# A change to a kernel

A Trainium2 kernel in raw Bass. Each change is traced through the code before it is run; then its result is given, and at the end why.

## The inputs

From the reference program:

~~~python
D_MODEL = 1024
BATCH = 1
SEQ = 256
DEPTH = 1
CHUNK = 64
PLE_DIM = 256
BRANCH_WIDTH = D_MODEL // 2
N_BRANCH = 4
SG_BLOCK = 128
SG_GROUPS = 4
SG_WIDTH = BRANCH_WIDTH
GLA_HEADS = 4
GLA_DK = 64
GLA_DV = BRANCH_WIDTH // GLA_HEADS
GLA_RANK = 16
GLA_TAU = 16.0
ATT_HEADS = 8
ATT_HD = BRANCH_WIDTH // ATT_HEADS
ATT_BAND = 9
MAX_REL = 256
REL_TABLE = CHUNK + MAX_REL
CONV_WIDTH = BRANCH_WIDTH
CONV_K = 31
D_FF = 4 * D_MODEL
EPS = 1e-6
NEG_INF = -1e30
IN_SPLITS = (SG_WIDTH, SG_WIDTH,
             GLA_HEADS * GLA_DK, GLA_HEADS * GLA_DK, GLA_HEADS * GLA_DV, GLA_HEADS * GLA_DV, GLA_RANK,
             ATT_HEADS * ATT_HD, ATT_HEADS * ATT_HD, ATT_HEADS * ATT_HD,
             CONV_WIDTH, CONV_WIDTH)
IN_COLS = 2 * SG_WIDTH + 2 * GLA_HEADS * GLA_DK + 2 * GLA_HEADS * GLA_DV + GLA_RANK + 3 * ATT_HEADS * ATT_HD + 2 * CONV_WIDTH
M_HEADS = 4
M_HEAD_DIM = 128
M_WIDTH = M_HEADS * M_HEAD_DIM
M_CONV = 4
M_CHUNK = 64
A_HEADS = 8
A_HEAD_DIM = 64
N_MOD = 6
def setup_inputs(seed=0):
    out = dict(first_inputs(seed))
    for name, value in second_inputs(seed + 1).items():
        if name != "x":
            out[name + "_2"] = value
    return out
def setup_inputs(seed=0):
    import zlib
    import numpy as np
    out = dict(_drawn_inputs(seed))
    spreads = {}
    factors = {'sg_ln_g': 4.262,
     'sg_ln_b': 8.0,
     'gla_b_a': 4.42,
     'gla_norm_g': 3.788,
     'conv_dw_b': 4.11,
     'conv_ln_g': 3.356,
     'conv_ln_b': 8.0,
     'b_gate': 8.0,
     'norm3_g': 8.0,
     'b_ple_gate': 8.0,
     'ada_b_2': 2.75,
     'norm1_g_2': 8.0,
     'norm2_g_2': 8.0,
     'normf_g_2': 26.611,
     'conv_b_2': 175.21,
     'm_norm_g_2': 31.552}
    for name, (base, spread) in spreads.items():
        noise = np.random.default_rng([zlib.crc32(name.encode()), seed]).standard_normal(out[name].shape)
        drawn = base * np.exp(spread * noise) if base else spread * noise
        out[name] = jnp.asarray(drawn.astype(out[name].dtype))
    for name, factor in factors.items():
        out[name] = (out[name] * factor).astype(out[name].dtype)
    return out
~~~

## The kernel

This version passes the check below. Parts that the changes do not touch are left out, as marked.

~~~python
from contextlib import ExitStack
import numpy as np
import concourse.bass as bass
from concourse import mybir
F32 = mybir.dt.float32
F32R = mybir.dt.float32r
I32 = mybir.dt.int32
ALU = mybir.AluOpType
ACT = mybir.ActivationFunctionType
AXX = mybir.AxisListType.X
D = 1024
T = 256
KD = 8
SLAB = 8
# ... lines 15 to 59 left out
    f("w_down_2", (0,), 0, 8, NF2)
    return p
NAMES = (["v", "gv", "gk", "cg", "ca", "ga", "u", "gq", "gr", "aq", "ak", "av",
# ... lines 63 to 69 stand in the diff
def main_banks():
    out, n = {}, 0
    for name, (kind, w, lead, c0, m, K) in zip(NAMES, plan()):
# ... lines 73 to 88 left out
    off, at = {}, 0
# ... lines 90 to 119 left out
def slab_ends():
    out, u = {}, 0
    for name, (kind, w, lead, c0, m, K) in zip(NAMES, plan()):
# ... lines 123 to 128 left out
            u += m // 128 * K
            if u % SLAB == 0:
                out[name, 0] = out[name, 1] = u // SLAB - 1
    return out
ADA = [66, 68, 70, 72, 74, 77, 79, 81] + [97 + i * 13 // 10 for i in range(40)]
SUMS = [ADA[8 * b + 7] + 2 for b in range(6)]
TURNS = [186, 188, 190, 192]
STEPS = {
    "r1": ([3], [4], [3, 5]),
    "xa": ([], [5, 6, 7, 8, 9], [5, 6, 7, 8]),
    "sg": ([14, 14], [8, 11, 12, 15, 16, 22, 24, 25, 26], [9, 23, 24]),
    "gla": ([19, 26, 28, 30, 32, 33, 34, 39], [20, 22, 24, 27, 29, 31, 36, 38, 41, 43],
            [20, 21, 22, 26, 33, 34, 37, 39, 42]),
# ... lines 142 to 144 left out
    "conv": ([73, 78], [*(n for n in range(18, 70) if n not in (36, 41, 63, 64)), 72, 75, 76, 79, 80, 81, 82, 83],
             [73, 75, 78, 79, 80, 81, 82]),
    "trig": ([], [98, 100, 102, 104, 106, 108], [104, 110]),
# ... lines 148 to 156 stand in the diff
    "mlstm": ([191, 193, 195, 197, 199, 203, 206, 208, 209, 211],
              [188, 192, 194, 198, 201, 202, 204, 204, 207, 210, 213, 213, 214],
              [192, 195, 197, 199, 202, 206, 208, 209, 211, 213]),
# ... lines 160 to 166 stand in the diff
    "zfin": ([], [236, 237, 238], [236, 237]),
}
WARM = 10
TAPS = [3] * 13 + [4] * 2 + [5] * 3 + [3, 2] + [1] * 10 + [2] * 7 + [3] * 11
class Signal:
    def __init__(self, h):
        self.h, self.n, self.value, self.fixed = h, 0, {}, False
    def up(self, *name, by=1):
        self.n += by
        for each in (name if isinstance(name[0], tuple) else (name,)):
            self.value[each] = self.n
        return self.h, by
    def at(self, *name):
        return self.h, self.value[name] if self.fixed else 0
# ... lines 181 to 185 left out
    def wait_ge(self, h, value):
        if self.seen.get(h.name, 0) < value:
            self.seen[h.name] = value
            self.engine.wait_ge(h, value)
# ... lines 190 to 194 left out
def build(nc, A, out):
# ... lines 196 to 199 left out
    EVENTS, ENDS = events(), slab_ends()
    steps = [{}, {}, {}]
    for name, after in STEPS.items():
        for of, each in zip(steps, after if isinstance(after, tuple) else (after,) * 3):
# ... lines 204 to 211 left out
    with ctx:
        def sb(name, shape, dt=F32, c=ctx):
            return c.enter_context(nc.sbuf_tensor(name, shape, dt))
        every = []
        def signals(names):
            of = [Signal(ctx.enter_context(nc.semaphore(name))) for name in names.split()]
# ... lines 218 to 227 left out
        H = sb("H", [128, KD, T])
# ... lines 229 to 236 left out
        nrm = sb("nrm", [128, 5 * T])
        acc, aw, std = nrm[:, 0:T], nrm[:, T:2 * T], nrm[:, 2 * T:3 * T]
        rbc, rbc2 = nrm[:, 3 * T:4 * T], nrm[:, 4 * T:5 * T]
        hv = [t512[i][:, j * T:(j + 1) * T] for i in range(2) for j in range(2)]
        banks = [ctx.enter_context(nc.psum_tensor(f"bank{i}", [128, 512], F32)) for i in range(8)]
# ... lines 242 to 248 left out
        merged = s1("merged", [128, 8, T])
# ... lines 250 to 254 left out
        Zhi, Zlo = (Yhi[1], Yhi[2]), (Ylo[1], Ylo[2])
# ... lines 256 to 283 left out
        ple = s2("ple", [128, 8, T])
# ... lines 285 to 300 left out
        mpad = s3("mpad", [128, 8, 3 + T])
# ... lines 302 to 307 left out
        a8 = s3("a8", [128, 8, T])
# ... lines 309 to 327 left out
        a8r = (a8r0, a8r1)
# ... lines 329 to 337 left out
        def col(name, i=0, p=slice(0, 128)):
            return cols[p, COFF[name] + i:COFF[name] + i + 1]
# ... lines 340 to 344 left out
        half = lambda j: slice(j * T, (j + 1) * T)
# ... lines 346 to 353 left out
        hi, lo_v, mm, drained_s, drained_v = signals("hi lo_v mm drained_s drained_v")
        sq, added, summed, root, rstd = signals("sq added summed root rstd")
# ... lines 356 to 363 left out
        emb_s, emb_v, emb_m = signals("emb_s emb_v emb_m")
# ... lines 365 to 369 left out
        gate_s, merge_v, merge_s = signals("gate_s merge_v merge_s")
        res_v, trig_v, trig_s = signals("res_v trig_v trig_s")
        ada_v, ada_s, ada_pe, red_v, mod_v, mod_s = signals("ada_v ada_s ada_pe red_v mod_v mod_s")
        r2_v, aw_v, aw_pe, aw_s, rb_v = signals("r2_v aw_v aw_pe aw_s rb_v")
        shift_s, shift_v, mqk_v, mqk_s = signals("shift_s shift_v mqk_v mqk_s")
        fin_v, fin_s, ifg_v, ifg_s, ifg_pe = signals("fin_v fin_s ifg_v ifg_s ifg_pe")
        ml_v, ml_s, ml_pe, rope_v = signals("ml_v ml_s ml_pe rope_v")
        turn_in = signals("turn0 turn1")
# ... lines 378 to 383 left out
        main = {of: banks[n] for of, n in main_banks().items()}
        def drained(name, p):
            return (drained_s if drained_s.has(name, p) else drained_v).at(name, p)
        def sync_program(sp):
            w = Waiting(sp)
            def load_slab(s):
# ... lines 390 to 392 left out
                sp.dma_start(raw[:, s % NRAW, :], A["stream"][s]).then_inc(*raw_in[s % NRAW].up(s, by=16))
            def fetch(n):
                if n < 48:
                    if n >= 3:
                        w.wait_ge(*ada_v.at(n - 3))
                    else:
                        w.wait_ge(*gla_s.at("hi", 3))
                        w.wait_ge(*gla_v.at("lo", 3))
                        w.wait_ge(*gla_pe.at("o", 1))
                    sp.dma_start(araw[:, n % 3, :], A["ada"][n % 8, :, (n // 8) * 1024:(n // 8) * 1024 + 1024]
                                 ).then_inc(*ar_in[n % 3].up(n, by=16))
            def ada():
                fetch(0)
                fetch(1)
                for n in range(48):
                    fetch(n + 2)
                    yield
            def rope():
                for p in range(4):
                    w.wait_ge(*drained("aqk", p))
                    if p >= 2:
                        w.wait_ge(*rope_v.at("done", p - 2))
                    for q in range(4):
                        to, of = slice(32 * q, 32 * q + 32), slice(32 * (q ^ 1), 32 * (q ^ 1) + 32)
                        sp.dma_start(a8r[p % 2][to, :, :], a8[of, 2 * p:2 * p + 2, :]
                                     ).then_inc(*turn_in[p % 2].up(p, by=16))
                    yield
            tasks = {"ada": ada(), "rope": rope()}
            for s in range(4):
                load_slab(s)
            sp.dma_start(cols[:, 8:NCOL], A["cols"][:, 8:NCOL]).then_inc(*cols_in.up("in", by=16))
            load_slab(4)
            load_slab(5)
            sp.dma_start(mats[:, :], A["mats"]).then_inc(*mats_in.up("in", by=16))
            load_slab(6)
            for name in NAMES:
                if name == "gq":
                    sp.dma_start(TB[:, :, :], A["TB"]).then_inc(*tb_in.up("in", by=16))
                if name == "ff1":
                    w.wait_ge(*mm.at("wo", 3))
                    sp.dma_start(posi, A["pos"]).then_inc(*pos_in.up("in", by=16))
                    sp.dma_start(pT, A["pT"]).then_inc(*pT_in.up("in", by=16))
                if name == "mq0":
                    w.wait_ge(*mm.at("pg", 3))
# ... lines 437 to 455 left out
        def tensor_program(pe):
# ... lines 457 to 548 left out
            def att():
# ... lines 550 to 565 left out
                for hp in range(4):
                    for hf in range(2):
                        b, sp = banks[6 + hf], pbuf[hf][0]
# ... lines 569 to 665 left out
            def att2():
# ... lines 667 to 679 left out
                for hp in range(4):
                    for hf in range(2):
                        b, sp = banks[5 + hf], pbuf2[hf][0]
# ... lines 683 to 707 left out
            tasks = {"r1": r1(), "r4": r4(), "conv": conv(), "sg": sg(), "gla": gla(), "att": att(), "sums": sums(), "r2": r2(),
                     "A": normed(), "ifg": ifg_task(), "mlstm": mlstm(), "att2": att2()}
            def ready(name, k):
# ... lines 711 to 714 left out
                if name == "br0":
                    w.wait_ge(*sg_s.at("hi", k // 2))
                    w.wait_ge(*sg_v.at("lo", k // 2))
                    return Yhi[0][:, k, :], Ylo[0][:, k, :]
                if name == "br1":
                    w.wait_ge(*gla_s.at("hi", k))
                    w.wait_ge(*gla_v.at("lo", k))
                    return Yhi[2][:, k, :], Ylo[2][:, k, :]
                if name == "br3":
                    w.wait_ge(*conv_s.at("hi", k))
                    w.wait_ge(*conv_v.at("lo", k))
                    return Yhi[0][:, k, :], Ylo[0][:, k, :]
                if name == "br2":
                    w.wait_ge(*att_s.at("hi", k))
# ... lines 729 to 736 stand in the diff
                    w.wait_ge(*ga_s.at(of, k))
                    w.wait_ge(*ga_v.at(of, k))
                    return Ahi[:, k, :], Alo[:, k, :]
# ... lines 740 to 742 left out
                    return Fhi[:, k, :], Flo[:, k, :]
                if name == "ple":
# ... lines 745 to 751 stand in the diff
                    w.wait_ge(*shift_v.at("pg", T + 1))
                    return hib[:, k, :], lob[:, k, :]
                if name == "pa":
                    w.wait_ge(*att2_s.at("hi", k))
                    w.wait_ge(*att2_v.at("lo", k))
                    return Yahi[:, k, :], Yalo[:, k, :]
                if name == "pm":
                    w.wait_ge(*ml_s.at("hi", k))
                    w.wait_ge(*ml_v.at("lo", k))
                    return Ymhi[:, k, :], Ymlo[:, k, :]
                if name == "wo2":
                    w.wait_ge(*merge2_s.at(k // 2))
                    w.wait_ge(*merge2_v.at("lo", k // 2))
                    return Mhi[:, k, :], Mlo[:, k, :]
                if name in ("zg0", "zu0"):
                    w.wait_ge(*ah_s.at("wo2", k))
                    w.wait_ge(*ah_v.at("wo2", k))
                    w.wait_ge(*shift_s.at("wo2", T + 1))
                    w.wait_ge(*shift_v.at("wo2", T + 1))
# ... lines 771 to 773 left out
                    w.wait_ge(*xu_v.at(k // 2))
                    return Uhi[:, k, :], Ulo[:, k, :]
# ... lines 776 to 782 stand in the diff
                    w.wait_ge(*xa_s.at(k))
                    w.wait_ge(*xa_v.at(k))
                return Ahi[:, k, :], Alo[:, k, :]
            u, held = 0, []
            def bank(name, p):
                if (name, p) in ASIDE:
                    return banks[ASIDE[name, p]]
                if len(held) >= 3:
                    w.wait_ge(*drained(*held[-3]))
# ... lines 792 to 806 left out
            def first_product(name):
                nonlocal u
                _, _, _, _, m, K = PLAN[name]
                bs = [bank(name, tt) for tt in range(2)]
                ts = [slice(tt * 128, (tt + 1) * 128) for tt in range(2)]
                for k in range(K):
# ... lines 813 to 825 left out
                    for tt in range(2):
                        i = pe.matmul(bs[tt][:, 0:m], xh[:, ts[tt]], wl, start=False, stop=k == K - 1)
                        of = [(name, tt)] * (k == K - 1) + [("slab", u // SLAB - 1)] * (tt == 1 and u % SLAB == 0)
# ... lines 829 to 836 left out
            for name in NAMES[1:]:
                kind, _, _, _, m, K = PLAN[name]
                if kind == "T":
                    bs = [bank(name, tt) for tt in range(2)]
                    for k in range(K):
                        xh, xl = ready(name, k)
                        wh, wl = weights(m // 128)
                        for tt in range(2):
                            o, ts, last = bs[tt][:, 0:m], slice(tt * 128, (tt + 1) * 128), k == K - 1
# ... lines 846 to 848 left out
                            of = [(name, tt)] * last + [("slab", u // SLAB - 1)] * (tt == 1 and u % SLAB == 0)
                            if of:
                                i.then_inc(*mm.up(*of))
# ... lines 852 to 854 left out
                wide = name in WIDE
                for p in range(-(-m // 2)):
# ... lines 857 to 865 stand in the diff
                        os = [b[:, half(j)] for j in range(2)]
                    for k in range(K):
                        xh, xl = ready(name, k)
                        for j in range(nt):
# ... lines 870 to 876 left out
                            of = [(name, p)] * last + [("slab", u // SLAB - 1)] * (u % SLAB == 0)
                            if of:
                                i.then_inc(*mm.up(*of))
# ... lines 880 to 896 left out
        def vector_program(v):
# ... lines 898 to 1001 left out
            def sg():
# ... lines 1003 to 1019 left out
                for gp in range(2):
                    w.wait_ge(*sg_pe.at(gp))
                    for n in range(2):
                        bv = banks[(4, 7)[gp]][:, :].rearrange("p (g n i) -> p g n i", g=2, n=2)[:, :, n, :]
                        ov = o[gp].rearrange("p (g n i) -> p g n i", g=2, n=2)[:, :, n, :]
                        bias = bc1[:, 1280 + gp * 256:1280 + gp * 256 + 256].rearrange("p (g i) -> p g i", g=2)
                        v.tensor_tensor(ov, bv, bias, ALU.add).then_inc(*sg_v.up("add", gp, n))
# ... lines 1027 to 1233 left out
            def xb():
# ... lines 1235 to 1240 left out
            def normed():
                w.wait_ge(*sq.at("A", 1))
                v.tensor_tensor(t512[0][:, :], t512[0][:, :], t512[1][:, :], ALU.add).then_inc(*added.up("A", 1))
                yield
                for p in (2, 3):
                    w.wait_ge(*added.at("A", p - 1))
                    w.wait_ge(*sq.at("A", p))
                    v.tensor_tensor(t512[0][:, :], t512[0][:, :], t512[1][:, :], ALU.add).then_inc(*added.up("A", p))
# ... lines 1249 to 1251 left out
            def final():
                w.wait_ge(*rstd.at("A"))
                for k in range(8):
                    v.scalar_tensor_tensor(out=H[:, k, :], in0=H[:, k, :], scalar=col("fg", k), in1=rbc,
                                           op0=ALU.mult, op1=ALU.mult).then_inc(*res_v.up("fin", k))
                    if k % 2:
                        yield
            def emb():
                for p in range(4):
                    ahead("pg", p, lambda k: modg[:, k:k + 1], hib, lob)
                    weighted(p)
                    yield
# ... lines 1264 to 1270 stand in the diff
                            y, o = mpad[:, ct, c:c + T], mqk[:, ct, :]
                            if c == 0:
                                v.tensor_scalar(o, y, col("c2w", 4 * ct), col("c2b", ct), ALU.mult, ALU.add
                                                ).then_inc(*mqk_v.up(p, c, j))
                            else:
                                w.wait_ge(*mqk_v.at(p, c - 1, j))
                                v.scalar_tensor_tensor(out=o, in0=y, scalar=col("c2w", 4 * ct + c), in1=o,
# ... lines 1278 to 1298 left out
            def mlstm():
# ... lines 1300 to 1312 left out
                for hp in range(2):
# ... lines 1314 to 1388 left out
                    for i in HF:
                        h = 2 * hp + i
                        w.wait_ge(*ml_s.at("hi", h))
                        v.tensor_tensor(Ymlo[:, h, :], hsc[:, i, 1, :], Ymhi[:, h, :].bitcast(F32), ALU.subtract
                                        ).then_inc(*ml_v.up("lo", h))
                    yield
            def rope():
                for p in range(4):
                    a, r = a8[:, 2 * p:2 * p + 2, :], a8r[p % 2]
                    w.wait_ge(*trig_s.at("cos"))
                    w.wait_ge(*turn_in[p % 2].at(p))
                    for j in range(2):
                        i = v.tensor_tensor(r[:, j, :], r[:, j, :], sinT[:, :], ALU.mult)
                    i.then_inc(*rope_v.up("m", p))
                    for j in range(2):
                        i = v.tensor_tensor(a8[:, 2 * p + j, :], a8[:, 2 * p + j, :], cosT[:, :], ALU.mult)
                    i.then_inc(*rope_v.up("c", p))
                    w.wait_ge(*rope_v.at("c", p))
# ... lines 1407 to 1415 stand in the diff
                     "r2": r2(), "xb": xb(), "A": normed(), "emb": emb(), "final": final(), "mconv": mconv(), "ifg": ifg_task(), "mlstm": mlstm(),
                     "rope": rope(), "att2": att2(), "x4": x4()}
            def scaled_low(k, g, hi_, lo_, tile=None):
                return v.scalar_tensor_tensor(out=lo_[:, k, 0:T], in0=H[:, k if tile is None else tile, :], scalar=g,
                                              in1=hi_[:, k, 0:T].bitcast(F32), op0=ALU.mult, op1=ALU.subtract)
            def gain(tag, p, of):
                w.wait_ge(*(drained_v if tag == "wo" else res_v).at(tag, p))
                for k in (2 * p, 2 * p + 1):
                    w.wait_ge(*ga_s.at(tag, k))
                    scaled_low(k, col(of, k), Ahi, Alo).then_inc(*ga_v.up((tag, k)))
            def ahead(tag, p, g, hi_, lo_):
                w.wait_ge(*(drained_v if tag == "wo2" else res_v).at(tag, p))
# ... lines 1428 to 1444 left out
            def gate_pair(name, p, b):
                g, mg = gates[:, 2 * p:2 * p + 2, :], merged[:, 2 * p:2 * p + 2, :]
                w.wait_ge(*gate_s.at(name[2], p // 2))
                if name == "br0":
# ... lines 1449 to 1474 stand in the diff
                for j in range(2):
                    v.tensor_tensor(sg_[:, 0, half(j)], bs[j][:, 0:T], rbc, ALU.mult)
                for j in range(2):
                    i = v.tensor_copy(shb[:, j:j + 1], bs[j][:, T:T + 1])
                i.then_inc(*drained_v.up(("zg0", 0)))
            def fin_zu():
                fin_zg()
                w.wait_ge(*mm.at("zu0", 0))
                w.wait_ge(*x4_v.at(7))
                bs, t = [main["zu0", 0], banks[5]], t512[1]
                for j in range(2):
                    v.tensor_tensor(t[:, half(j)], bs[j][:, 0:T], rbc, ALU.mult)
                for j in range(2):
                    i = v.tensor_copy(shb[:, 2 + j:3 + j], bs[j][:, T:T + 1])
                i.then_inc(*drained_v.up(("zu0", 0)))
# ... lines 1490 to 1503 left out
            def after_pair(name, p, b):
# ... lines 1505 to 1521 left out
                elif name == "ff1":
                    for q in ((p - 1, p) if p == 15 else (p - 1,)):
                        if q >= 0:
                            w.wait_ge(*xf_s.at(q))
                            v.tensor_tensor(flat(Flo, q), t512[1 - q % 2][:, :], flat(Fhi, q).bitcast(F32),
                                            ALU.subtract).then_inc(*xf_v.up(q))
                elif name == "ff2":
                    w.wait_ge(*mm.at(name, p))
                    w.wait_ge(*r2_v.at("sq"))
                    for j in range(2):
                        i = v.tensor_tensor(ftmp[:, half(j)], b[:, half(j)], rbc2, ALU.mult)
                    i.then_inc(*drained_v.up((name, p)))
                    w.wait_ge(*drained_v.at(name, p))
                    v.tensor_tensor(H[:, pair, :], H[:, pair, :], ftmp[:, :].rearrange("p (j t) -> p j t", j=2), ALU.add
                                    ).then_inc(*res_v.up(name, p))
                    gain("ff2", p, "n3g")
                    add_squares("r3", p, t512[0])
                elif name == "pg":
                    t = araw[:, p % 3, 0:512]
# ... lines 1541 to 1556 stand in the diff
                elif name == "mv":
                    w.wait_ge(*mm.at(name, p))
                    w.wait_ge(*bc2_in.at("in"))
                    v.tensor_tensor(mv[:, p, :], b[:, :], bc2[:, :], ALU.add).then_inc(*drained_v.up((name, p)))
                elif name == "pm":
                    w.wait_ge(*mm.at(name, p))
                    w.wait_ge(*gab_s.at(p // 2))
                    v.tensor_tensor(mg2[:, pair, :], pairv(b), gab[:, pair, :], ALU.mult
                                    ).then_inc(*drained_v.up((name, p)))
                elif name == "pa":
                    g, mg = gab[:, 8 + 2 * p:10 + 2 * p, :], mg2[:, pair, :]
                    w.wait_ge(*mm.at(name, p))
                    w.wait_ge(*gab_s.at(2 + p // 2))
                    v.tensor_tensor(g, pairv(b), g, ALU.mult).then_inc(*drained_v.up((name, p)))
                    w.wait_ge(*drained_v.at(name, p))
                    v.tensor_tensor(mg, mg, g, ALU.add).then_inc(*merge2_v.up(p))
# ... lines 1573 to 1604 left out
                    v.tensor_tensor(Blo[:, :, :], pT, Bhi[:, :, :].bitcast(F32), ALU.subtract).then_inc(*emb_v.up("lo"))
# ... lines 1606 to 1623 left out
            for q in range(2):
                first_low(q)
                c = slice(q * 512, q * 512 + 512)
                w.wait_ge(*hi.at("half", q))
                v.tensor_tensor(wlo[:, 0, c], raw[:, 0, c], whi[:, 0, c].bitcast(F32), ALU.subtract
                                ).then_inc(*lo_v.up(("half", q), (q - 1,)))
# ... lines 1630 to 1636 left out
            v.tensor_tensor(scr[:, 0:512], scr[:, 0:512], scr[:, 512:1024], ALU.add).then_inc(*added.up("r1", 2))
            w.wait_ge(*added.at("r1", 2))
            v.tensor_tensor(t512[0][:, :], t512[0][:, :], scr[:, 0:512], ALU.add).then_inc(*added.up("r1", 3))
# ... lines 1640 to 1646 stand in the diff
                    if n == int(n) and n >= 1:
                        low_part(int(n) + 3)
                    for task in v_steps.get(n, ()):
                        if task in tasks:
                            next(tasks[task], None)
                after(name)
        def scalar_program(a):
            w = Waiting(a)
            highs = set()
            def high_part(s):
# ... lines 1657 to 1660 left out
                if s >= NHL:
                    w.wait_ge(*mm.at("slab", s - NHL))
# ... lines 1663 to 1758 left out
            def exps(hp, buf, st, v_, s_):
                for hf in range(2):
                    w.wait_ge(*v_.at("n", hp, hf))
                    for j, x, y in TT:
                        i = a.activation(buf[hf][0][:, x:y], buf[hf][0][:, x:y], ACT.Exp,
                                         bias=st[:, 8 * hf + 2 + j:8 * hf + 3 + j],
# ... lines 1765 to 1817 left out
            def xb():
# ... lines 1819 to 1821 left out
            def emb():
# ... lines 1823 to 1832 left out
            def normed():
                w.wait_ge(*xb_v.at(7))
                square("A", 0, t512[0][:, :])
                square("A", 1, t512[1][:, :])
                yield
                for p in (2, 3):
                    w.wait_ge(*added.at("A", p - 1))
                    square("A", p, t512[1][:, :])
                    yield
                w.wait_ge(*rb_v.at("rb"))
                square_root("A", 7)
                yield
            def mconv():
                for p in range(4):
                    w.wait_ge(*mqk_v.at(p, 3, 1))
                    m = mqk[:, 2 * p:2 * p + 2, :]
                    a.activation(m, m, ACT.Silu).then_inc(*mqk_s.up(p))
                    yield
            def ifg_task():
# ... lines 1852 to 1857 left out
                a.activation(lf[:, :, :], lf[:, :, :], ACT.Ln, bias=1.0).then_inc(*ifg_s.up("ln"))
                yield
            def mlstm():
                for hp in range(2):
# ... lines 1862 to 1870 left out
                    for i in range(2):
                        w.wait_ge(*ml_pe.at("t", hp, i))
                        a.activation(Wt[:, i, :], banks[3 + i][:, 0:384], ACT.Copy).then_inc(*ml_s.up("p", hp, i))
                    yield
                    for i in range(2):
                        w.wait_ge(*ml_pe.at("h", hp, i))
                        a.activation(hsc[:, i, 0, :], banks[3 + i][:, 0:T], ACT.Square).then_inc(*ml_s.up("q", hp, i))
                    yield
                    for i in range(2):
                        w.wait_ge(*ml_pe.at("n", hp, i))
                        a.activation(hsc[:, i, 0, :], banks[3 + i][:, 0:T], ACT.Sqrt, scale=1.0 / 128, bias=col("eps")
                                     ).then_inc(*ml_s.up("root", hp, i))
                    yield
                    for i in range(2):
                        h = 2 * hp + i
                        w.wait_ge(*ml_v.at("y", h))
# ... lines 1887 to 1899 stand in the diff
                    g = sg_[:, 0, half(j)]
                    i = a.activation(g, g, ACT.Silu, bias=shb[:, j:j + 1])
# ... lines 1902 to 1904 left out
                a.activation(flat(Uhi, 0), sg_[:, 0, :], ACT.Copy).then_inc(*xu_s.up(0))
                yield
            tasks = {"mfin": mfin(), "zfin": zfin(), "r1": r1(), "xa": xa(), "conv": conv(), "sg": sg(), "gla": gla(), "att": att(), "trig": trig(), "ada": ada(),
                     "r2": r2(), "xb": xb(), "A": normed(), "emb": emb(), "mconv": mconv(), "ifg": ifg_task(), "mlstm": mlstm(),
                     "att2": att2(), "x4": x4()}
            def gain(tag, p, of):
                w.wait_ge(*(drained_v if tag == "wo" else res_v).at(tag, p))
# ... lines 1912 to 1920 stand in the diff
                    a.activation(hi_[:, :, c], src, ACT.Copy).then_inc(*shift_s.up(tag, c))
            def biased(name, p, b, dst, bias):
                w.wait_ge(*mm.at(name, p))
                for j in range(2):
                    i = a.activation(dst[:, 2 * p + j, :], b[:, half(j)], ACT.Identity, bias=col(bias[0], bias[1] + j))
                i.then_inc(*drained_s.up((name, p)))
            def copied(name, p, b, dst, f, **kw):
                w.wait_ge(*mm.at(name, p))
                a.activation(dst, b, f, **kw).then_inc(*drained_s.up((name, p)))
            def rows(name, p, dst, f):
                w.wait_ge(*rstd.at("r1c"))
                w.wait_ge(*mm.at(name, p))
                a.activation(dst, main[name, p][:, 0:PLAN[name][4]], f, scale=stat[:, 10 + p:11 + p]
                             ).then_inc(*drained_s.up((name, p)))
            def after_pair(name, p, b):
# ... lines 1936 to 1948 left out
                elif name == "aq":
                    copied(name, p, b[:, :], aq[:, pair, :], ACT.Copy, scale=0.125)
                elif name == "ak":
                    copied(name, p, b[:, :], ak[:, pair, :], ACT.Copy)
                elif name == "av":
                    copied(name, p, b[:, :], av[:, p, :], ACT.Copy)
                elif name[:2] == "gt":
                    if name != "gt0":
                        before = NAMES[NAMES.index(name) - 1]
                        w.wait_ge(*(drained_v.at("br0", p) if before == "br0" else merge_v.at(before, p)))
# ... lines 1959 to 1964 stand in the diff
                    gain("wo", p, "n2g")
                    if p:
                        w.wait_ge(*added.at("r2", p - 1))
                    square("r2", p, t512[0][:, :])
                elif name == "ff1":
# ... lines 1970 to 1975 left out
                    w.wait_ge(*drained_s.at(name, p))
                    a.activation(t[:, :], t[:, :], ACT.Square).then_inc(*xf_s.up("sq", p))
                    w.wait_ge(*xf_s.at("sq", p))
                    a.activation(flat(Fhi, p), t[:, :], ACT.Copy).then_inc(*xf_s.up(p))
# ... lines 1980 to 1984 left out
                elif name == "ple":
                    w.wait_ge(*emb_v.at("lo"))
# ... lines 1987 to 1996 stand in the diff
                        a.activation(spare, ones[:, 0:1], ACT.Sqrt)
                elif (name, p) == ("mq0", 0):
                    w.wait_ge(*rstd.at("r3"))
# ... lines 2000 to 2011 stand in the diff
                    biased(name, p, b, a8, ("baqk", 2 * p))
                elif name == "av2":
                    copied(name, p, b[:, :], av2[:, p, :], ACT.Copy)
# ... lines 2015 to 2018 left out
                elif name == "pa":
                    w.wait_ge(*merge2_v.at(p))
                    a.activation(Mhi[:, pair, :], mg2[:, pair, :], ACT.Copy).then_inc(*merge2_s.up(p))
                elif name == "wo2":
# ... lines 2023 to 2142 left out
def _arrays(x):
# ... lines 2144 to 2196 left out
    half = 32
# ... lines 2198 to 2237 left out
def kernel(**inputs):
# ... lines 2239 to 2242 left out
    A = {n: nc.dram_tensor("in_" + n, a.shape, mybir.dt.from_np(a.dtype), kind="ExternalInput").ap()
# ... lines 2244 to 2249 left out
~~~

## The check

Each version is built for the chip and then run in the instruction-level simulator with its race detector on. The run must end, and the outputs must be finite and agree with the reference within bounds. A version can fail by a data race, a semaphore race, a deadlock, NaN or inf, wrong values, a read of memory that it has not written, or a refusal by the build. The simulator fills memory that was never written with NaN and refuses most reads of bytes that still belong to an earlier tile.

## Change 1, to the kernel above

~~~diff
--- before.py
+++ after.py
@@ -63,7 +63,7 @@
           "gt0", "br0", "gt1", "br1", "gt2", "br2", "gt3", "br3", "wo", "ff1", "ff2", "ple", "pg",
           "mq0", "mq1", "mif", "mv", "aqk", "av2", "mo", "gab", "pm", "pa", "wo2"]
          + [f"{a}{j}" for j in range(NF2 // 2) for a in ("zg", "zu")] + ["dn"])
-WIDE = ("mq0", "zg0", "zu0")
+WIDE = ("mq0", "mq1", "zg0", "zu0")
 UNNORMED = ("v", "gv", "gk")
 AFTER_VECTOR = ("br3", "wo", "ff2", "pa", "wo2", "dn") + tuple(f"zu{j}" for j in range(1, NF2 // 2))
 ASIDE = {("gv", 1): 4}
@@ -148,9 +148,9 @@
     "ada": ([], ADA, [58]),
     "sums": (SUMS, [n + 1 for n in SUMS] + [SUMS[5] + 3], []),
     "r2": ([98], [96, 100, 101], [98]),
-    "xb": ([], [173, 173, 174, 174, 174], [173, 173, 174, 174]),
+    "xb": ([], [175, 176, 177, 178, 178], [175, 176, 177, 178]),
     "emb": ([], [165, 167, 169], [165, 167, 169]),
-    "A": ([183], [177, 178, 181, 186], [175, 178, 180, 184]),
+    "A": ([184], [180, 181, 183, 186], [179, 181, 183, 185]),
     "final": ([], [202, 206, 210, 214], []),
     "ifg": ([180, 186], [181, 185, 187], [182, 183]),
     "rope": ([], [189, 191, 192, 195], []),
@@ -160,7 +160,7 @@
     "att2": ([193, 198, 199, 200, 204, 205, 206, 210, 211, 212, 216, 218],
              [194, 196, 200, 201, 202, 206, 207, 208, 212, 213, 214, 219],
              [194, 198, 200, 200, 204, 206, 206, 210, 212, 212, 216, 218]),
-    "mfin": ([], [175], [175]),
+    "mfin": ([], [173, 174, 177, 179], [174, 175, 177, 179]),
     "mconv": ([], [*range(177, 189)], [180, 183, 186, 189]),
     "r4": ([232.5], [], []),
     "x4": ([], [234, 235, 235, 235, 235], [234, 235, 235, 235]),
@@ -729,8 +729,9 @@
                     w.wait_ge(*att_v.at("lo", k))
                     return Yhi[1][:, k, :], Ylo[1][:, k, :]
                 if name == "wo":
-                    w.wait_ge(*merge_s.at(k // 2))
-                    w.wait_ge(*merge_v.at("lo", k // 2))
+                    of = (3, k - 6) if k >= 6 else (k // 2,)
+                    w.wait_ge(*merge_s.at(*of))
+                    w.wait_ge(*merge_v.at("lo", *of))
                     return Zhi[k // 4][:, k % 4, :], Zlo[k // 4][:, k % 4, :]
                 if name in ("ff1", "pg"):
                     of = {"ff1": "wo", "pg": "ff2"}[name]
@@ -745,7 +746,7 @@
                     w.wait_ge(*emb_s.at("hi"))
                     w.wait_ge(*emb_v.at("lo"))
                     return Bhi[:, k, :], Blo[:, k, :]
-                if name == "mq0":
+                if name in ("mq0", "mq1"):
                     w.wait_ge(*ah_s.at("pg", k))
                     w.wait_ge(*ah_v.at("pg", k))
                     w.wait_ge(*shift_s.at("pg", T + 1))
@@ -776,7 +777,7 @@
                 if name[0] == "z":
                     w.wait_ge(*x4_s.at(k))
                     w.wait_ge(*x4_v.at(k))
-                elif NAMES.index(name) > NAMES.index("mq0"):
+                elif NAMES.index(name) > NAMES.index("mq1"):
                     w.wait_ge(*xb_s.at(k))
                     w.wait_ge(*xb_v.at(k))
                 else:
@@ -857,9 +858,10 @@
                     nt = min(2, m - 2 * p)
                     b = bank(name, p)
                     if wide:
-                        second = 5 if (name, p) in (("mq0", 1), ("zu0", 0)) else 4
+                        second = 5 if (name, p) in (("mq0", 1), ("mq1", 1), ("zu0", 0)) else 4
                         os = [b[:, 0:T + 2], banks[second][:, 0:T + 2]]
-                        w.wait_ge(*(red_v.at(5) if name == "mq0" else ml_s.at("root", 1, 1)))
+                        w.wait_ge(*(red_v.at(5) if name == "mq0" else drained_v.at("mq0", p) if name == "mq1"
+                                    else ml_s.at("root", 1, 1)))
                         if name == "zu0":
                             w.wait_ge(*att2_s.at("p", 3, 0))
                     else:
@@ -1264,7 +1266,7 @@
             def mconv():
                 w.wait_ge(*mpad_g.at("set"))
                 for p in range(4):
-                    w.wait_ge(*(fin_s.at(p) if p < 2 else drained("mq1", p - 2)))
+                    w.wait_ge(*fin_s.at(p))
                     for c in range(4):
                         for j in range(2):
                             ct = 2 * p + j
@@ -1407,9 +1409,9 @@
                     v.tensor_tensor(a, a, r[:, :, :], ALU.add).then_inc(*rope_v.up("done", p))
                     yield
             def mfin():
-                fin_b(0)
-                fin_b(1)
-                yield
+                for p in range(4):
+                    fin_b(p)
+                    yield
             def zfin():
                 yield from fin_zu()
             tasks = {"mfin": mfin(), "zfin": zfin(), "r1": r1(), "xa": xa(), "conv": conv(), "sg": sg(), "gla": gla(), "att": att(), "trig": trig(), "ada": ada(), "sums": sums(),
@@ -1449,26 +1451,36 @@
                     v.tensor_tensor(mg, pairv(b), g, ALU.mult).then_inc(*drained_v.up((name, p)))
                     return
                 v.tensor_tensor(g, pairv(b), g, ALU.mult).then_inc(*drained_v.up((name, p)))
+                if (name, p) == ("br3", 3):
+                    low_z(2)
+                    w.wait_ge(*drained_v.at(name, p))
+                    for j in range(2):
+                        v.tensor_tensor(mg[:, j, :], mg[:, j, :], g[:, j, :], ALU.add).then_inc(*merge_v.up(name, p, j))
+                    for j in range(2):
+                        w.wait_ge(*merge_s.at(p, j))
+                        v.tensor_tensor(Zlo[1][:, 2 + j, :], merged[:, 6 + j, :], Zhi[1][:, 2 + j, :].bitcast(F32),
+                                        ALU.subtract).then_inc(*merge_v.up("lo", p, j))
+                    return
                 w.wait_ge(*drained_v.at(name, p))
                 v.tensor_tensor(mg, mg, g, ALU.add).then_inc(*merge_v.up(name, p))
-                if name == "br3":
-                    for q in ((p - 1, p) if p == 3 else (p - 1,)):
-                        if q >= 0:
-                            at = slice(2 * (q % 2), 2 * (q % 2) + 2)
-                            w.wait_ge(*merge_s.at(q))
-                            v.tensor_tensor(Zlo[q // 2][:, at, :], merged[:, 2 * q:2 * q + 2, :],
-                                            Zhi[q // 2][:, at, :].bitcast(F32), ALU.subtract
-                                            ).then_inc(*merge_v.up("lo", q))
+                if name == "br3" and p:
+                    low_z(p - 1)
+            def low_z(q):
+                at = slice(2 * (q % 2), 2 * (q % 2) + 2)
+                w.wait_ge(*merge_s.at(q))
+                v.tensor_tensor(Zlo[q // 2][:, at, :], merged[:, 2 * q:2 * q + 2, :],
+                                Zhi[q // 2][:, at, :].bitcast(F32), ALU.subtract).then_inc(*merge_v.up("lo", q))
             def fin_b(p):
-                w.wait_ge(*mm.at("mq0", p))
-                bs = [main["mq0", p], banks[4 + p]]
+                of = ("mq0", p) if p < 2 else ("mq1", p - 2)
+                w.wait_ge(*mm.at(*of))
+                bs = [main[of], banks[4 + p % 2]]
                 for j in range(2):
                     v.tensor_tensor(mpad[:, 2 * p + j, 3:3 + T], bs[j][:, 0:T], rbc2, ALU.mult
                                     ).then_inc(*fin_v.up("m", p, j))
                 for j in range(2):
                     i = v.tensor_tensor(shb[:, 2 * p + j:2 * p + j + 1], bs[j][:, T:T + 1], col("bmqk", 2 * p + j),
                                         ALU.add)
-                i.then_inc(*drained_v.up(("mq0", p)))
+                i.then_inc(*drained_v.up(of))
             def fin_zg():
                 w.wait_ge(*mm.at("zg0", 0))
                 bs = [main["zg0", 0], banks[4]]
@@ -1541,16 +1553,25 @@
                     w.wait_ge(*mm.at(name, p))
                     w.wait_ge(*rstd.at("r3"))
                     for j in range(2):
-                        i = v.tensor_tensor(t[:, half(j)], b[:, half(j)], rbc, ALU.mult)
-                    i.then_inc(*drained_v.up((name, p)))
+                        v.tensor_tensor(t[:, half(j)], b[:, half(j)], rbc, ALU.mult
+                                        ).then_inc(*drained_v.up((name, p, j), (name, p)))
                     low_part(ENDS[name, p] + 3)
+                    if p == 3:
+                        for j in range(2):
+                            w.wait_ge(*emb_s.at("pg", p, j))
+                            v.tensor_tensor(ple[:, 6 + j, :], ple[:, 6 + j, :], t[:, half(j)], ALU.mult
+                                            ).then_inc(*emb_m.up(p, j))
+                        for j in range(2):
+                            w.wait_ge(*emb_m.at(p, j))
+                            v.tensor_tensor(H[:, 6 + j, :], H[:, 6 + j, :], ple[:, 6 + j, :], ALU.add
+                                            ).then_inc(*res_v.up((name, p, j), (name, p)))
+                        next(tasks["emb"])
+                        return
                     w.wait_ge(*emb_s.at("pg", p))
                     v.tensor_tensor(ple[:, pair, :], ple[:, pair, :], t.rearrange("p (j t) -> p j t", j=2), ALU.mult
                                     ).then_inc(*emb_m.up(p))
                     w.wait_ge(*emb_m.at(p))
                     v.tensor_tensor(H[:, pair, :], H[:, pair, :], ple[:, pair, :], ALU.add).then_inc(*res_v.up(name, p))
-                    if p == 3:
-                        next(tasks["emb"])
                 elif (name, p) == ("mq0", 0):
                     w.wait_ge(*aw_s.at("root"))
                     v.reciprocal(rbc2, std).then_inc(*rb_v.up("rb"))
@@ -1640,7 +1661,7 @@
             for name in NAMES:
                 for what, n in EVENTS[name]:
                     if what == "pair":
-                        if (name, n) in ENDS and ENDS[name, n] >= 1 and name != "pg":
+                        if (name, n) in ENDS and ENDS[name, n] >= 1 and name != "pg" and (name, n) != ("br3", 3):
                             low_part(ENDS[name, n] + 3)
                         after_pair(name, n, main[name, n])
                         continue
@@ -1887,13 +1908,13 @@
                         a.activation(Ymhi[:, h, :], hsc[:, i, 1, :], ACT.Copy).then_inc(*ml_s.up("hi", h))
                     yield
             def mfin():
-                for p in range(2):
-                    w.wait_ge(*drained_v.at("mq0", p))
+                for p in range(4):
+                    w.wait_ge(*(drained_v.at("mq0", p) if p < 2 else drained_v.at("mq1", p - 2)))
                     for j in range(2):
                         m = mpad[:, 2 * p + j, 3:3 + T]
                         i = a.activation(m, m, ACT.Identity, bias=shb[:, 2 * p + j:2 * p + j + 1])
                     i.then_inc(*fin_s.up(p))
-                yield
+                    yield
             def zfin():
                 w.wait_ge(*drained_v.at("zg0", 0))
                 for j in range(2):
@@ -1912,9 +1933,12 @@
                 for k in (2 * p, 2 * p + 1):
                     a.activation(Ahi[:, k, :], H[:, k, :], ACT.Copy, scale=col(of, k)).then_inc(*ga_s.up((tag, k)))
             def ahead(tag, p, g, hi_):
-                w.wait_ge(*(drained_v if tag == "wo2" else res_v).at(tag, p))
                 w.wait_ge(*mod_v.at("gg"))
+                if (tag, p) != ("pg", 3):
+                    w.wait_ge(*(drained_v if tag == "wo2" else res_v).at(tag, p))
                 for k in (2 * p, 2 * p + 1):
+                    if (tag, p) == ("pg", 3):
+                        w.wait_ge(*res_v.at(tag, p, k - 6))
                     a.activation(hi_[:, k, 0:T], H[:, k, :], ACT.Copy, scale=g(k)).then_inc(*ah_s.up((tag, k)))
             def shift(tag, src, hi_):
                 for c in (T, T + 1):
@@ -1959,6 +1983,11 @@
                     biased(name, p, b, gates, ("bgate", 8 * int(name[2]) + 2 * p))
                 elif name == "br3":
                     q = slice(2 * (p % 2), 2 * (p % 2) + 2)
+                    if p == 3:
+                        for j in range(2):
+                            w.wait_ge(*merge_v.at(name, p, j))
+                            a.activation(Zhi[1][:, 2 + j, :], merged[:, 6 + j, :], ACT.Copy).then_inc(*merge_s.up(p, j))
+                        return
                     w.wait_ge(*merge_v.at(name, p))
                     a.activation(Zhi[p // 2][:, q, :], merged[:, pair, :], ACT.Copy).then_inc(*merge_s.up(p))
                 elif name == "wo":
@@ -1987,10 +2016,10 @@
                     copied(name, p, b[:, :], ple[:, pair, :], ACT.Copy)
                 elif name == "pg":
                     t = araw[:, p % 3, 0:512]
-                    w.wait_ge(*drained_v.at(name, p))
                     for j in range(2):
-                        i = a.activation(t[:, half(j)], t[:, half(j)], ACT.Sigmoid, bias=col("bple", 2 * p + j))
-                    i.then_inc(*emb_s.up("pg", p))
+                        w.wait_ge(*drained_v.at(name, p, j))
+                        a.activation(t[:, half(j)], t[:, half(j)], ACT.Sigmoid, bias=col("bple", 2 * p + j)
+                                     ).then_inc(*emb_s.up(("pg", p, j), ("pg", p)))
                     high_part(ENDS[name, p] + 4)
                     if p == 3:
                         next(tasks["emb"])
@@ -2000,12 +2029,6 @@
                     w.wait_ge(*aw_pe.at("aw"))
                     a.activation(std, banks[6][:, 0:T], ACT.Sqrt, scale=1.0 / D, bias=col("eps2")
                                  ).then_inc(*aw_s.up("root"))
-                elif name == "mq1":
-                    w.wait_ge(*mm.at(name, p))
-                    for j in range(2):
-                        k = 4 + 2 * p + j
-                        i = a.activation(mpad[:, k, 3:3 + T], b[:, half(j)], ACT.Identity, bias=col("bmqk", k))
-                    i.then_inc(*drained_s.up((name, p)))
                 elif name == "mif":
                     copied(name, p, b[:, 0:T], ifg[:, :], ACT.Identity, bias=col("bmi"))
                 elif name == "aqk":
~~~

### Trace

1. Hunks in order.
 - `WIDE` gains "mq1".
 - `STEPS` moves "xb" (vector 173-174 to 175-178), "A", and "mfin" (vector 175 to 173, 174, 177, 179).
 - TensorE "wo" waits per half pair for k = 6, 7.
 - "mq1" reads `hib`/`lob` instead of the `xb` result in `Ahi`/`Alo`, and the `xb` branch begins after "mq1".
 - Wide "mq1" puts its second half in banks 4 and 5 and waits for `drained_v.at("mq0", p)`.
 - `mconv` waits on `fin_s.at(p)` for all p. Vector `mfin` runs four `fin_b`.
 - "br3" pair 3 is split by half, with `low_z`. `fin_b` covers p = 0..3, `shb` columns 0..7 and `mpad` tiles 0..7.
 - "pg" is split by half and pair 3 gets its own path. The early `low_part` is skipped for ("br3", 3).
 - ScalarE `mfin` covers four pairs, `ahead`, "br3" and "pg" follow the halves, and the old "mq1" branch goes.

2. What do the step numbers mean? The vector loop has `low_part(int(n) + 3)` for an integer n, so they are slab numbers. A slab is 8 units, and a pair of 128-column tiles with K = 8 is 16 units, or two slabs. `TURNS = [186, 188, 190, 192]` fits the four aqk pairs. Counting back through mv (4 slabs) and mif (1), with each turn one step after its pair's end, mq1 pairs end at 178 and 176, mq0 pairs at 174 and 172, and pg pairs at 170, 168, 166, 164. The `emb` steps 165, 167, 169 each come one step after the end of a pg pair.

3. Half names on "pg". `drained_v.up((name, p, j), (name, p))` assigns ("pg", p) twice, and the second assignment is the one that stays, so `at("pg", p)` means both halves. The same holds for `emb_s` and `res_v`. For p = 3, vector waits `emb_s.at("pg", 3, j)`, multiplies, waits `emb_m.at(3, j)` and adds into `H`. ScalarE `ahead` waits `res_v.at("pg", 3, k - 6)` with k = 6, 7, giving j = 0, 1. Every name read has an increment.

4. "br3" pair 3. Vector multiplies into g and signals `drained_v`, then runs `low_z(2)`, which needs `merge_s.at(2)` from ScalarE's pair 2. It then waits `drained_v`, adds each half with `merge_v.up(name, p, j)`, and waits `merge_s.at(3, j)`. ScalarE waits `merge_v.at("br3", 3, j)` first. There is no cycle. "wo" with k = 6 reads ("lo", 3, 0) and (3, 0), both produced. `low_z` is defined after `gate_pair` but only called later, which Python permits. The skipped `low_part` is left to the slab step, whose `low_part(int(n) + 3)` line is unconditional for a whole n >= 1; the exact event list is left out.

5. Banks of wide "mq1". Pair 0 puts its second half in bank 4, last read by `fin_b(0)`, whose final copies raise `drained_v` ("mq0", 0). TensorE waits for exactly that. Pair 1 does the same with bank 5 and ("mq0", 1). In `fin_b(2)`, `banks[4 + p % 2]` is bank 4 and p = 3 gives bank 5, matching `second`. Later users: `mlstm` takes banks 3 and 4, and att2 takes 5 and 6. By then the rotation `w.wait_ge(*drained(*held[-3]))` has made TensorE wait for the mq1 pairs. Output width T + 2 = 258 fp32 fits a 2 KiB bank.

6. Does `fin_b(2)` have its column operands? It writes `shb[:, 4:6]` and `fin_b(3)` writes 6:8, where formerly only columns 0..3 appear in printed use. The allocation of `shb` is left out, so the width cannot be settled here. `col("bmqk", 2 * p + j)` reaches index 7, which the removed ScalarE branch also reached with k = 4 + 2p + j.

7. Moved `mfin`: who writes `rbc2`, and what orders it before `fin_b(0)`? The writer is vector's ("mq0", 0) pair event: `w.wait_ge(*aw_s.at("root"))`, `v.reciprocal(rbc2, std).then_inc(*rb_v.up("rb"))`. That branch ends there; the next printed line is `elif name == "mv"`. The reader is `fin_b(0)`: `w.wait_ge(*mm.at(*of))`, then `v.tensor_tensor(mpad[...], bs[j][:, 0:T], rbc2, ALU.mult)`. No wait on `rb_v` stands in `fin_b` or in vector `mfin`.

8. Trip by hand. Before the change, vector ran pair ("mq0", 0), then `xb` at 173, 173, 174, 174, 174, then `mfin` at 175. The body of `xb` is left out, but it comes after the root and normalises by it; any wait on `rb_v` there stood in front of `fin_b(0)`. After the change, slab 172 ends pair ("mq0", 0): the pair event runs `low_part(175)` first, then the reciprocal. Step 173 follows; its only listed vector task is `mfin`, so `fin_b(0)` is issued. `xb` comes at 175. On the printed lines, reciprocal and `fin_b(0)` stand next to each other with only a wait on `mm` between.

9. Does `mm.at("mq0", 0)` order it indirectly? TensorE's mq0 matmuls wait on `ah_s`, `ah_v`, `shift_s`, `shift_v` and `red_v.at(5)`, none of which follows the reciprocal. `mm` can already be met when the reciprocal is issued. So the read of `rbc2` has no completion wait on its writer.

10. Does VectorE queue order suffice? The Trainium skill says on the vector engine page that the drain does not make a same-engine read-after-write safe: the tail of a tile just written is read stale without a semaphore. The kernel acts on this everywhere, as in `w.wait_ge(*emb_m.at(p))` and `w.wait_ge(*mqk_v.at(p, c - 1, j))` after vector's own writes. `rbc2` is 256 columns, read in full by the next vector operation. The hazard is real and sits on every schedule, since it is an absent wait.

11. Remaining places. `mconv` p = 2 waits `fin_s.at(2)`, raised by ScalarE's `mfin` after `drained_v` ("mq1", 0); "mfin" comes before "mconv" in the table, and at 177 `fin_b(2)` is issued first. No cycle appears. mq1 reading `hib` needs it intact up to slab 178; `xb` results are read through `Ahi`/`Alo`, which differ from `hib`. Aliases of `hib` are left out.

12. Weighing. The half-pair splits and the bank reuse close. The move of `mfin` ahead of `xb` leaves `fin_b(0)` reading `rbc2` after `v.reciprocal(rbc2, std)` with no wait on `rb_v`; that is certain in the issue order. The width of `shb`, aliases of `hib` and a wait inside unseen lines remain as doubts. The forecast is a data race on `rbc2`, reported by the race detector.

Verdict before the run: it fails with a data race (chance of passing: 17 in 100).

### Result

The version failed with a data race.

~~~text
RaceCondition: Single-core race (core 0)
READ(nrm) without proper synchronization with prior op WRITE(nrm) which is DVE instruction #674, but this READ is only synchronized with DVE instructions through #671.
Prior Instruction I-10845 : DVE Reciprocal wait:S[aw_s]>=1 out=[dt.float32@nrm_set+1024:[[1280, 128], [1, 256]]] in=[dt.float32@nrm_set+512:[[1280, 128], [1, 256]]]  update:S[rb_v]++1
Current Instruction I-10849 : DVE TensorTensor out=[dt.float32@mpad_set+3:[[2072, 128], [1, 256]]] in=[dt.float32@bank1_set:[[512, 128], [1, 256]], dt.float32@nrm_set+1024:[[1280, 128], [1, 256]]] op=AluOpType.mult  update:S[fin_v]++1
~~~

## Trying a fix

Steps 7 to 10 found it. The WRITE is #674, I-10845, the reciprocal into `nrm` at 1024 (4T, `rbc2`); the READ, I-10849, is `fin_b(0)`'s multiply into `mpad` at 3, synchronized only through #671. `fin_b` must wait for `rb_v`, keeping `mfin` early.

~~~diff
--- before.py
+++ after.py
@@ -1474,4 +1474,5 @@
                 of = ("mq0", p) if p < 2 else ("mq1", p - 2)
                 w.wait_ge(*mm.at(*of))
+                w.wait_ge(*rb_v.at("rb"))
                 bs = [main[of], banks[4 + p % 2]]
                 for j in range(2):
~~~

The wait stands before every `rbc2` read in `fin_b`, and its increment comes from the reciprocal issued earlier on the same engine, which needs only `aw_s`, so no cycle arises. It adds no storage. What remains is what the first fault may have hidden: aliases of `hib` until slab 178, and other users of banks 4 and 5 in left-out lines. These lower the odds moderately. Chance of passing: 82 in 100.

The patched version passed the check.

The run confirms that the missing wait was the fault the check met and that the check finds no second one behind it; the patched version was not run on a chip. The patch cures the fault: the wait adds just the order the read needs, and `Waiting` emits it once. The printed lines show no other place to mend.

## Why change 1 failed

The rule, from the message: a read must be synchronised with the completion of the write it depends on, also when both stand on VectorE. Before the change, a wait on `rb_v` inside vector `xb` likely protected `fin_b`, since `xb` ran first; its body is left out.

Chip harm is unclear and not run. The vector engine page of the Trainium skill reports stale reads of a `[P,1]` scalar operand and of a tile's tail, and that one intervening VectorE operation removes them. The read here starts at the first column of `rbc2`, and the lines that would show what runs between the two operations are left out.

The trace in hindsight. The forecast was right. Steps 7 and 8 decided it: no `rb_v` wait in `fin_b`, and `mfin` now ahead of `xb`.

Step 10 goes too far. "The hazard is real" on the chip is not shown: the page's stale cases are a `[P,1]` scalar operand and a `tensor_copy` of the tail, whereas this read is a tensor operand that starts at column 0. That `fin_b(0)` is "the next vector operation" is not shown either, as the instruction names in the message leave room between the two. The last sentence of step 8 errs in the same way: the printed loop calls `low_part(int(n) + 3)` at a whole-numbered step before its tasks, so that call stands between the reciprocal and `fin_b(0)`. Whether it issues anything there rests on left-out lines, and it changes nothing for the missing wait. "The kernel acts on this everywhere" is false, since this very `fin_b` lacks the wait.

The part of step 8 on what guarded the old order, and the event order, rest on left-out lines; the result bears out that the reciprocal comes before `fin_b(0)`. Step 5 calls the last operations of `fin_b` copies; they are `ALU.add` operations, which changes nothing for the banks. The doubts of step 6 on the width of `shb` and of step 11 on aliases of `hib` did not come true: the patched version keeps all four pairs and the reads of `hib` for mq1, and it passed.

To carry over. When a task is rescheduled ahead of another on the same VectorE queue, list each operand it reads and find a wait that still runs before the read and orders it after the producer's completion, because a wait executed by the displaced task may have been the only protection.
